# A change to a kernel

A Trainium2 kernel in raw Bass. Each change is traced through the code before it is run; then its result is given, and at the end why.

## The inputs

From the reference program:

~~~python
D_MODEL = 1024
BATCH = 1
SEQ = 256
DEPTH = 1
N_MIXERS = 3
N_LAYERS_A = len(range(0, DEPTH, N_MIXERS))
N_LAYERS_B = len(range(1, DEPTH, N_MIXERS))
N_LAYERS_C = len(range(2, DEPTH, N_MIXERS))
DEEPNORM_ALPHA = (2.0 * DEPTH) ** 0.25
DEEPNORM_BETA = (8.0 * DEPTH) ** -0.25
LN_EPS = 1e-5
A_HEADS = 8
A_HEAD_DIM = D_MODEL // A_HEADS
MOBA_BLOCK = 256
MOBA_TOPK = 3
MOBA_Q_CHUNK = 16
REL_BUCKETS = 32
REL_MAX_DIST = 128
B_GROUPS = 8
B_WIDTH = 2 * D_MODEL
B_CHUNK = 128
C_HEADS = 4
C_KEY_DIM = D_MODEL // 2
C_VAL_DIM = D_MODEL
C_DK = C_KEY_DIM // C_HEADS
C_DV = C_VAL_DIM // C_HEADS
C_GATE_RANK = 16
C_GATE_NORMALIZER = 16.0
C_CHUNK = 64
C_IN_WIDTH = 2 * C_KEY_DIM + 2 * C_VAL_DIM + C_GATE_RANK
N_EXPERTS = 32
TOP_K = 4
D_EXPERT = D_MODEL
SWIGLU_LIMIT = 7.0
SWIGLU_ALPHA = 1.702
MOE_ROW_BLOCK = 128
MIX_WIDTH = D_MODEL
HGRN_WIDTH = MIX_WIDTH // 2
HGRN_HEADS = 4
HGRN_HEAD_DIM = HGRN_WIDTH // HGRN_HEADS
CONV_WIDTH = MIX_WIDTH - HGRN_WIDTH
CONV_K = 3
def setup_inputs(seed=0):
    out = dict(first_inputs(seed))
    for name, value in second_inputs(seed + 1).items():
        if name != "x":
            out[name + "_2"] = value
    return out
def setup_inputs(seed=0):
    import zlib
    import numpy as np
    out = dict(_drawn_inputs(seed))
    spreads = {}
    factors = {'moe_b_gate_up': 8.0, 'moe_b_down': 7.851, 'hgrn_norm_g_2': 2.713}
    for name, (base, spread) in spreads.items():
        noise = np.random.default_rng([zlib.crc32(name.encode()), seed]).standard_normal(out[name].shape)
        drawn = base * np.exp(spread * noise) if base else spread * noise
        out[name] = __import__('jax').numpy.asarray(drawn.astype(out[name].dtype))
    for name, factor in factors.items():
        out[name] = (out[name] * factor).astype(out[name].dtype)
    return out
~~~

## The kernel

This version passes the check below. Parts that the changes do not touch are left out, as marked.

~~~python
from contextlib import ExitStack
import numpy as np
import concourse.bass as bass
from concourse import mybir
P = 128
T, D = 256, 1024
NT = T // P
KC = D // P
H = 8
N_EXP, TOPK, FE = 32, 4, 1024
CAP = 64
EXTRA = T * TOPK // (CAP + 1)
EXTRA_AFTER = 8
RESIDUAL_AT = 24
HG = 4
CB = 4
FF = 2816
FB = FF // P
UPG = FB // 2
LEVELS = (1, 2, 4, 8, 16, 32, 64)
ALPHA = 2.0 ** 0.25
LN_EPS, RMS_EPS = 1e-5, 1e-6
# ... lines 23 to 25 left out
SLOT = 4096
SLOTS = 9
PIECES_E = 6
SPLIT_X, SCRATCH, W2_FIRST, SPLIT_FIRST, SPLIT_LAST = 0, 1, 3, 6, 8
W2_PLACES = 6
SPLITS = 3
IN_PIECES = 14
PAIRS = H // 2
IN_PARTS = 3 * PAIRS
HALF = SLOT // 2
# ... lines 36 to 39 left out
UP, DOWN, PIECES = IN2 + IN_PIECES, IN2 + IN_PIECES + FB, IN2 + IN_PIECES + FB + FB // 2
# ... lines 41 to 78 left out
def build(nc, x, xT, rel_bias, a_w_in, a_w_out, ln_g, ln_b, w_router, b_router, w_gu, b_gu, w_down, b_down,
# ... lines 80 to 83 left out
    with ExitStack() as ctx:
        def sb(name, shape, start, dt=f32):
            return nc.alloc_sbuf_tensor_at(name, shape, dt, offset=SBUF_BASE + 4 * start)
        def sem(name):
            return ctx.enter_context(nc.semaphore(name))
        f32r = mybir.dt.float32r
        ring = sb("ring", [P, SLOTS * SLOT], 0)
        x_hi, x_lo = (sb(n, [P, KC, T], SPLIT_X * SLOT + j * KC * T, f32r) for j, n in enumerate(("x_hi", "x_lo")))
        w_hi, w_lo = (sb(n, [P, SPLITS, HALF], SPLIT_FIRST * SLOT + j * SPLITS * HALF, f32r)
                      for j, n in enumerate(("w_hi", "w_lo")))
        arena = sb("arena", [P, 13720], SLOTS * SLOT)
        cst = sb("cst", [P, CONSTS], SLOTS * SLOT + 13720)
        vrow_a = sb("vrow_a", [P, P], SLOTS * SLOT + 13720 + CONSTS)
        vrow_b = sb("vrow_b", [36, P], SLOTS * SLOT + 13720 + CONSTS + P)
        vcol = sb("vcol", [P, 164], SLOTS * SLOT + 13720 + CONSTS + 2 * P)
        bank = [ctx.enter_context(nc.psum_tensor(f"bank{b}", [P, 512], f32)) for b in range(8)]
        def const(name, rows=P):
            return cst[0:rows, _C[name][0]:_C[name][1]]
        def at(start, *dims, rows=P):
            size = int(np.prod(dims))
            v = arena[0:rows, start:start + size]
            if len(dims) == 2:
                v = v.rearrange("p (a b) -> p a b", a=dims[0])
            if len(dims) == 3:
                v = v.rearrange("p (a b c) -> p a b c", a=dims[0], b=dims[1])
            return v
        def slot(s, a):
# ... lines 111 to 116 stand in the diff
        qT = at(2048, H, T)
        kT = at(4096, H, T)
        v_tok = at(6144, NT, D)
        bias = at(8192, H, T)
        prob = at(11264, 2, 3 * P)
        probT = at(12032, 2, 3 * P)
        OUT_BANKS = (4, 6, 5, 0)
        o_hi, o_lo = (sb(n, [P, H, T], SLOTS * SLOT + start, f32r) for n, start in (("o_hi", 2048), ("o_lo", 4096)))
# ... lines 125 to 133 left out
        row_g = at(8192, D)
        row_b = at(9216, D)
# ... lines 136 to 176 left out
        x2 = at(0, NT, D)
# ... lines 178 to 188 left out
        ss2 = at(11300, 16)
        sq_sum = at(11316, 16)
        post_g = at(11340, D)
        post_b = at(12364, D)
        def scratch(start, *dims):
            start += SCRATCH * SLOT
            v = ring[:, start:start + int(np.prod(dims))]
            return v.rearrange("p (a b) -> p a b", a=dims[0]) if len(dims) == 2 else v
        zl = scratch(0, HG, T)
        kl = scratch(1024, HG, T)
        ql = scratch(2048, HG, T)
        o_tok = scratch(0, NT, 512)
        att = scratch(3072, 8, P)
        att2 = scratch(4096, HG, P)
        lev = scratch(4608, 1 + len(LEVELS), P)
# ... lines 204 to 214 stand in the diff
        attn_w = [sem(f"attn_w{s}") for s in range(8)]
        a_out_in = [sem(f"a_out_in{s}") for s in range(2)]
        hi_ready, lo_ready, piece_used = sem("hi_ready"), sem("lo_ready"), sem("piece_used")
        first_hi, first_lo = sem("first_hi"), sem("first_lo")
        a_hi_ready, a_lo_ready = sem("a_hi_ready"), sem("a_lo_ready")
        ring_in = [sem(f"ring_in{s}") for s in range(SLOTS)]
# ... lines 221 to 250 left out
        var_ready, rough_ready = sem("var_ready"), sem("rough_ready")
# ... lines 252 to 258 left out
        gb_ready, gc_ready, ch_read, conv_ready = sem("gb_ready"), sem("gc_ready"), sem("ch_read"), sem("conv_ready")
        dec_ready, z_ready, ql_ready = sem("dec_ready"), sem("z_ready"), sem("ql_ready")
        lv_ps, lv_ready, o2_ps, o2_sq, o2_ready = (sem("lv_ps"), sem("lv_ready"), sem("o2_ps"), sem("o2_sq"),
                                                   sem("o2_ready"))
        mT_ps, mT_ready, mix_ps, mix_sq, x3_ready = (sem("mT_ps"), sem("mT_ready"), sem("mix_ps"), sem("mix_sq"),
# ... lines 264 to 270 stand in the diff
        EXTRA_ACT = dict(xe=1, xeT=2, sig=3, actT=4, selgT=5, y=6)
        EXTRA_PE = dict(xe=1, xeT=2, gate_up=6, actT=7, selgT=8, down=10, done=11)
        EXTRA_FROM = 2
        def step_of(steps, k, name):
            return k * max(steps.values()) + steps[name]
        def extra_item(k):
            return k * EXTRA_PE["done"] + EXTRA_FROM
# ... lines 278 to 286 left out
        def w2_place(pos, size=HALF):
            start = W2_FIRST * SLOT + pos % W2_PLACES * HALF
            return ring[:, start:start + size]
# ... lines 290 to 332 left out
        def _(sp):
            for j in range(2):
                part = slice(j * HALF // 2, (j + 1) * HALF // 2)
                sp.dma_start(at(0, 2 * D)[:, part], xT[:, part]).then_inc(xb_in if j else xa_in, 16)
                sp.dma_start(a_place(0)[:, part], a_w_in[0, :, part]).then_inc(attn_w[0] if j else first_in, 16)
            for p in range(1, 8):
                sp.dma_start(a_place(p), a_w_in[p, :, :]).then_inc(attn_w[p % 8], 16)
                if p == 1:
                    sp.dma_start(cst[:, :], consts[:, :]).then_inc(rest_in, 16)
            sp.wait_ge(xT_lo, 2)
            sp.dma_start(x_tok, x.rearrange("(t p) d -> p t d", p=P)).then_inc(x_in, 16)
            for p in range(8, IN_PARTS):
                sp.wait_ge(lo_ready, max(p - 7, p - A_PLACES + 1))
                sp.dma_start(a_place(p), a_w_in[p, :, :]).then_inc(attn_w[p % 8], 16)
            def a_free(s):
                return min(2 * (s - A_FIRST) + 2, IN_PARTS) if s != A_FIRST else IN_PARTS
            for g in range(2):
                sp.wait_ge(lo_ready, a_free(A_OUT[g]))
                sp.dma_start(slot(A_OUT[g], 4), a_w_out[g * 512:(g + 1) * 512, :].rearrange("(c p) n -> p c n", p=P)
                             ).then_inc(a_out_in[g], 16)
            def load_piece(n):
                src, row0, a = expert_piece(n % PIECES_E)
                sp.dma_start(slot(n % SLOTS, a),
                             src[n // PIECES_E, row0:row0 + a * P, :].rearrange("(p c) n -> p c n", p=P)
                             ).then_inc(ring_in[n % SLOTS], 16)
            for n in (4, 5, A_FIRST):
                sp.wait_ge(lo_ready, a_free(n))
                load_piece(n)
            for g in range(2):
                sp.wait_ge(lo_ready, OUT1 + 2 * g + 2)
                load_piece(A_OUT[g])
            sp.wait_ge(out_ps, NT)
# ... lines 365 to 368 left out
            for n in range(SLOTS, first_late):
                sp.wait_ge(piece_done, n - SLOTS + 1)
                load_piece(n)
            sp.wait_ge(items_ready, 1)
            n_extra = sp.value_load(item_exp[0:1, EXTRA:EXTRA + 1], min_val=0, max_val=EXTRA)
            with sp.Fori(0, EXTRA) as i:
                with sp.If(i < n_extra):
                    e = sp.value_load(item_exp[0:1, bass.ds(i, 1)], min_val=0, max_val=N_EXP - 1)
                    sp.wait_ge(extra_pe, extra_item(i))
                    for s in range(PIECES_E):
                        src, row0, a = expert_piece(s)
                        sp.dma_start(slot((first_late + s) % SLOTS, a),
                                     src[bass.ds(e, 1), row0:row0 + a * P, :].rearrange("o (p c) n -> p (o c) n", p=P)
                                     ).then_inc(extra_in, 16)
            sp.wait_ge(extra_pe, extra_item(n_extra) - 1)
            for n in range(first_late, N_EXP * PIECES_E):
                sp.wait_ge(piece_done, n - SLOTS + 1)
                load_piece(n)
            def wait_used(pos):
                if pos < 0:
                    sp.wait_ge(piece_done, place_free(W2_FIRST + pos % W2_PLACES // 2))
                elif pos < OUT2_POS:
                    sp.wait_ge(lo_ready, IN2 + pos + 1)
                elif pos < UP_POS:
                    sp.wait_ge(mix_ps, 3 + (pos - OUT2_POS) // 2)
                else:
                    sp.wait_ge(lo_ready, UP + pos - UP_POS + 1)
            for pos, dst, src in w2_loads:
                if OUT2_POS <= pos < UP_POS:
                    wait_used(pos + 1 - W2_PLACES)
# ... lines 399 to 408 stand in the diff
            pool.dma_start(behind_sb, behind[:, :]).then_inc(rel_in, 16)
            pool.dma_start(relb_sb, rel_bias[:, :]).then_inc(rel_in, 16)
            fc = ffn_conv.rearrange("j (f p) -> (j f) p", p=P)
            pool.dma_start(vrow_a[:, :], fc[0:P, :]).then_inc(vrow_in, 16)
            pool.dma_start(vrow_b[0:4, :], fc[P:132, :]).then_inc(vrow_in, 16)
# ... lines 414 to 424 left out
            pool.dma_start(row_g, row(ln_g[0, :], D)).then_inc(ln0_in, 16)
            pool.dma_start(row_b, row(ln_b[0, :], D)).then_inc(ln0_in, 16)
# ... lines 427 to 437 left out
            pool.dma_start(row_g, row(ln_g[1, :], D)).then_inc(ln1_in, 16)
            pool.dma_start(row_b, row(ln_b[1, :], D)).then_inc(ln1_in, 16)
            pool.wait_ge(moe_done, NT)
            pool.dma_start(lev, levels[:, :, :]).then_inc(lev_in, 16)
            pool.wait_ge(x2_ready, NT)
# ... lines 443 to 454 stand in the diff
            def turn(dst, src, rows=P):
                return pe.transpose(dst, src, ident[0:rows, 0:rows])
            def product(p, dst, tokens_stationary=False, fresh=0):
                pe.wait_ge(*((first_lo, 1) if p == 0 else (lo_ready, p + 1)))
                hi, lo = (v[:, p % SPLITS, :].rearrange("p (c n) -> p c n", c=KC) for v in (w_hi, w_lo))
                for j in range(2):
                    part = slice(j * P, (j + 1) * P)
                    for c in range(KC):
                        if p == 0 and j == 0 and c == KC // 2:
                            pe.wait_ge(xT_lo, 2)
                            pe.wait_ge(lo_ready, 1)
                        if fresh and j == 0:
                            pe.wait_ge(hT_hi, fresh * KC - KC + c + 1)
                            pe.wait_ge(hT_lo, fresh * KC - KC + c + 1)
                        for n, (w, a) in enumerate(((hi, x_hi), (hi, x_lo), (lo, x_hi))):
                            lhs, rhs = (a[:, c, part], w[:, c, :]) if tokens_stationary else (w[:, c, part], a[:, c, :])
                            last = mm(dst[:, j * T:(j + 1) * T], lhs, rhs, start=c == 0 and n == 0,
                                      stop=c == KC - 1 and n == 2)
# ... lines 473 to 503 left out
            for r in range(IN_PARTS):
                j, part = r // 3, r % 3
                if r >= 3:
                    pe.wait_ge(*((proj_dve, j) if part == 1 else (proj_act, 2 * j - (part == 0))))
                for half, last in enumerate(product(IN1 + r, bank[4 + part], part == 2)):
                    if half:
                        last.then_inc(proj_ps, 1)
                    elif r == 0:
                        pe.wait_ge(rel_in, 48)
                        mm(bank[7][0:H, :], relb_sb, bucket_sb, start=True, stop=True).then_inc(rel_ps, 1)
# ... lines 514 to 542 left out
            def out_part(q, t):
                pe.wait_ge(lo_ready, OUT1 + q + 1)
                for h in (2 * q, 2 * q + 1):
                    hi, lo = (like(v, OUT1 + q)[:, h % 2, :] for v in (w_hi, w_lo))
                    a_hi, a_lo = (v[:, h, t * P:(t + 1) * P] for v in (o_hi, o_lo))
                    for g in range(2):
                        cols = slice(g * 512, (g + 1) * 512)
# ... lines 550 to 592 left out
            mm(bank[0][:, N_EXP:2 * N_EXP], before, chosen[:, 1, :], start=False, stop=True).then_inc(rank_ps, 1)
# ... lines 594 to 647 left out
            for i in range(N_EXP):
# ... lines 649 to 653 left out
                for s in range(4):
                    n = PIECES_E * i + s
                    pe.wait_ge(ring_in[n % SLOTS], 16 * (n // SLOTS + 1))
                    gate_up(s, slot(n % SLOTS, 2)).then_inc(piece_done, 1)
# ... lines 658 to 692 left out
                for s in range(2):
                    n = PIECES_E * i + 4 + s
                    pe.wait_ge(ring_in[n % SLOTS], 16 * (n // SLOTS + 1))
                    down_e(s, slot(n % SLOTS, 4)).then_inc(piece_done, 1)
                if i == 0:
# ... lines 698 to 700 left out
                    mm(bank[4][:, 3:4], const("incl", N_EXP), blocks, start=True, stop=True).then_inc(span_ps, 1)
                if pause:
# ... lines 703 to 708 left out
                    with pe.Fori(0, EXTRA) as k:
                        with pe.If(k < n_extra):
# ... lines 711 to 718 left out
                            for s in range(4):
                                gate_up(s, slot((PIECES_E * (EXTRA_AFTER + 1) + s) % SLOTS, 2)).then_inc(extra_pe, 1)
# ... lines 721 to 746 left out
            def turn_tokens(src, ready, ps):
# ... lines 748 to 750 left out
                pe.wait_ge(*ready(0))
# ... lines 752 to 754 left out
                pe.wait_ge(*ready(1))
                for b in range(4):
                    half(b, 0, 1)
                    half(b, 1, 1).then_inc(ps, 1)
            turn_tokens(xn, lambda t: (xn_ready, t + 1), hT_ps)
            for r in range(8):
                if r < 4:
                    pe.wait_ge(hT_lo, min(KC, 2 * r + 2))
# ... lines 763 to 780 left out
            done = 0
# ... lines 782 to 805 left out
            def mix(t, g, chunks):
                w = w2_place(OUT2_POS + 2 * g, SLOT).rearrange("p (c n) -> p c n", c=KC)
                for c in chunks:
                    lhs = mixT[:, c, t * P:(t + 1) * P] if c < HG else gb[:, c - HG, t * P:(t + 1) * P]
                    last = mm(bank[2 + 2 * t + g][:, :], lhs, w[:, c, :], start=c == HG, stop=c == HG - 1)
                return last
            pe.wait_ge(conv_ready, CB)
            for g in range(2):
                pe.wait_ge(w2_in[(OUT2_POS + 2 * g) % W2_PLACES], w2_count[OUT2_POS + 2 * g])
                for t in range(NT):
                    mix(t, g, range(HG, KC))
# ... lines 817 to 821 left out
                        last = turn(bank[6 + g][:, j * T + t * P:j * T + (t + 1) * P],
                                    o_tok[:, t, h * P:(h + 1) * P])
                last.then_inc(mT_ps, 1)
            pe.wait_ge(mT_ready, 4)
            for t in range(NT):
# ... lines 827 to 833 stand in the diff
                if f >= 2:
                    pe.wait_ge(up_ready, f - 1)
# ... lines 836 to 864 stand in the diff
            copy = nc.scalar.copy
            activate = nc.scalar.activation
            log_exp = "natural_log_exp_and_others"
            nc.scalar.preload_act_table_set(log_exp)
# ... lines 869 to 875 stand in the diff
                if SPLITS <= p < OUT1 + SPLITS:
                    act.wait_ge(proj_ps, p - SPLITS + 1)
                elif p == OUT1 + SPLITS:
                    act.wait_ge(proj_ps, IN_PARTS)
                elif IN2 <= p < IN2 + SPLITS:
                    act.wait_ge(piece_done, place_free(SPLIT_LAST))
                elif IN2 + SPLITS <= p < UP + SPLITS:
                    act.wait_ge(r2_ps, p - IN2 - SPLITS + 1)
                elif UP + SPLITS <= p < DOWN + SPLITS:
                    act.wait_ge(up_ps, p - UP - SPLITS + 1)
                elif p >= DOWN + SPLITS:
                    act.wait_ge(piece_used, p - DOWN - SPLITS + 1)
                copy(like(w_hi, p), pieces[p][2]).then_inc(hi_ready, 1)
            def evict_hi(first, gain):
                for c in range(KC):
                    if c % 2 == 0:
                        act.wait_ge(hT_ps, first + c // 2 + 1)
                    activate(x_hi[:, c, :], bank[c // 2][:, c % 2 * T:(c % 2 + 1) * T], ACT.Copy,
                             scale=vcol[:, gain + c:gain + c + 1]).then_inc(hT_hi, 1)
# ... lines 895 to 899 left out
            for j in range(2):
                act.wait_ge(xb_in if j else xa_in, 16)
                chunks = slice(j * KC // 2, (j + 1) * KC // 2)
                copy(x_hi[:, chunks, :], x_feat[:, chunks, :]).then_inc(xT_hi, 1)
# ... lines 904 to 906 left out
            def exps(h):
# ... lines 908 to 912 left out
                activate(p[:, P:3 * P], s[:, P:3 * P], ACT.Exp, bias=neg_max[:, h, 1:2],
                         accum_out=prob_sum[:, h, 1:2]).then_inc(exp_ready, 1)
            def take_probs(h):
# ... lines 916 to 918 left out
                copy(probT[:, h % 2, :], bank[2 + h % 2][:, 0:3 * P]).then_inc(pt_ready, 1)
            def take_values(j):
                act.wait_ge(o_ps, j + 1)
                copy(o_hi[:, 2 * j:2 * j + 2, :], bank[7][:, :].rearrange("p (h n) -> p h n", h=2)).then_inc(o_half, 1)
            for r in range(IN_PARTS):
                j, part = r // 3, r % 3
                act.wait_ge(proj_ps, r + 1)
                src = bank[4 + part][:, :].rearrange("p (c n) -> p c n", c=2)
                if part == 0:
                    activate(qT[:, 2 * j:2 * j + 2, :], src, ACT.Copy, scale=float(P) ** -0.5).then_inc(proj_act, 1)
                if part == 2:
                    copy(v_tok[:, :, j * 256:(j + 1) * 256], src).then_inc(proj_act, 1)
# ... lines 931 to 965 left out
            copy(xe, bank[2][:, :]).then_inc(xe_ready, 1)
            act.wait_ge(xeT_ps, 1)
            copy(xe_rows, bank[2][:, :]).then_inc(xeT_ready, 1)
            for i in range(N_EXP):
                act.wait_ge(hg_ready, i + 1)
                activate(sig, hg, ACT.Sigmoid, scale=SWI_ALPHA).then_inc(sig_ready, 1)
                pause = i == EXTRA_AFTER
                if i + 1 < N_EXP and not pause:
                    act.wait_ge(xe_ps, i + 2)
                    copy(xe, bank[2][:, :]).then_inc(xe_ready, 1)
                act.wait_ge(actT_ps, i + 1)
                copy(act_rows, bank[3][:, :]).then_inc(actT_ready, 1)
                if i + 1 < N_EXP and not pause:
                    act.wait_ge(xeT_ps, i + 2)
                    copy(xe_rows, bank[2][:, :]).then_inc(xeT_ready, 1)
                act.wait_ge(selgT_ps, i + 1)
                copy(gate_rows, bank[0][:, 0:T]).then_inc(selgT_ready, 1)
                act.wait_ge(piece_done, PIECES_E * (i + 1))
                copy(y_item, bank[3][:, :]).then_inc(y_ready, 1)
                if pause:
                    act.wait_ge(items_ready, 1)
                    n_extra = act.value_load(item_exp[0:1, EXTRA:EXTRA + 1], min_val=0, max_val=EXTRA)
                    with act.Fori(0, EXTRA) as k:
                        with act.If(k < n_extra):
                            act.wait_ge(extra_pe, step_of(EXTRA_PE, k, "xe") + EXTRA_FROM)
                            copy(xe, bank[2][:, :]).then_inc(extra_act, 1)
                            act.wait_ge(extra_pe, step_of(EXTRA_PE, k, "xeT") + EXTRA_FROM)
                            copy(xe_rows, bank[2][:, :]).then_inc(extra_act, 1)
                            act.wait_ge(extra_dve, step_of(EXTRA_DVE, k, "hg"))
                            activate(sig, hg, ACT.Sigmoid, scale=SWI_ALPHA).then_inc(extra_act, 1)
                            act.wait_ge(extra_pe, step_of(EXTRA_PE, k, "actT") + EXTRA_FROM)
                            copy(act_rows, bank[3][:, :]).then_inc(extra_act, 1)
                            act.wait_ge(extra_pe, step_of(EXTRA_PE, k, "selgT") + EXTRA_FROM)
                            copy(gate_rows, bank[0][:, 0:T]).then_inc(extra_act, 1)
                            act.wait_ge(extra_pe, step_of(EXTRA_PE, k, "down") + EXTRA_FROM)
                            copy(y_item, bank[3][:, :]).then_inc(extra_act, 1)
                    act.wait_ge(xe_ps, i + 2)
                    copy(xe, bank[2][:, :]).then_inc(xe_ready, 1)
                    act.wait_ge(xeT_ps, i + 2)
                    copy(xe_rows, bank[2][:, :]).then_inc(xeT_ready, 1)
            def squares_at(start, size):
                return at(6160 + start, size)
# ... lines 1008 to 1012 left out
            for t in range(NT):
                act.wait_ge(x2_ready, t + 1)
                activate(squares_at(t * D, D), x2[:, t, :], ACT.Square, accum_out=ss[:, t:t + 1]).then_inc(x_sq, 1)
# ... lines 1016 to 1018 left out
            for b in range(2):
# ... lines 1020 to 1022 left out
                activate(z, bank[b][:, :], ACT.Abs).then_inc(f_abs, 1)
                act.wait_ge(f_abs, b + 1)
                link(activate(z, z, ACT.Exp, scale=-1.0))
                activate(z, z, ACT.Ln, bias=1.0).then_inc(f_log, 1)
            for b in range(2):
                act.wait_ge(lfm_ready, b + 1)
                z = k2[:, 2 * b:2 * b + 2, :]
                activate(z, z, ACT.Exp).then_inc(k_ready, 1)
# ... lines 1031 to 1037 left out
            for b in range(2):
                split_hi(IN2 + 7 + b)
                act.wait_ge(r2_ps, 4 + b + 1)
                copy(v2[:, :, b * 256:(b + 1) * 256], both_tiles(4 + b)).then_inc(v_ready, 1)
            for b in range(2):
                split_hi(IN2 + 9 + b)
                act.wait_ge(r2_ps, 6 + b + 1)
                activate(sg2[:, :, b * 256:(b + 1) * 256], both_tiles(6 + b), ACT.Sigmoid).then_inc(g_sig, 1)
            def decay(n):
                act.wait_ge(dec_ready, n + 1)
                activate(zl, zl, ACT.Exp).then_inc(z_ready, 1)
            def take(r, b, dst, done):
                act.wait_ge(r2_ps, r + 1)
                copy(dst[:, 2 * (b % 2):2 * (b % 2) + 2, :].rearrange("p c n -> p (c n)"), bank[b][:, :]
                     ).then_inc(done, 1)
# ... lines 1053 to 1058 left out
            split_hi(IN2 + 13)
# ... lines 1060 to 1062 left out
            split_hi(UP)
# ... lines 1064 to 1067 left out
            for t in range(NT):
                for h in range(HG):
                    last = activate(kl[:, h, t * P:(t + 1) * P], bank[t][:, h * P:(h + 1) * P], ACT.Square,
                                    accum_out=ss[:, 2 + t * HG + h:3 + t * HG + h])
            last.then_inc(o2_sq, 1)
            rough_root(6)
            for g in range(2):
                act.wait_ge(mT_ps, g + 1)
                for j in range(2):
# ... lines 1077 to 1109 stand in the diff
                u = up_sb[:, f % 2, :].rearrange("p (g n) -> p g n", g=2)
                for g in range(2):
                    col = 2 * 2 * FB + g * FB + f
                    last = activate(cv[:, f % 2, g * T:(g + 1) * T], bank[4 + f % 2][:, g * T:(g + 1) * T], ACT.Copy,
                                    scale=vcol[:, col:col + 1])
                last.then_inc(cv_tap, 1)
                copy(u[:, :, 2:T + 2], bank[4 + f % 2][:, :].rearrange("p (g n) -> p g n", g=2)
# ... lines 1117 to 1132 stand in the diff
            link = Link(dve, dve_step)
            tt, ts, stt = dve.tensor_tensor, dve.tensor_scalar, dve.scalar_tensor_tensor
            def split_lo(p):
                dve.wait_ge(hi_ready, p + 1)
                tt(like(w_lo, p), pieces[p][2], like(w_hi, p).bitcast(f32), ALU.subtract).then_inc(lo_ready, 1)
            def evict_lo(first, gain):
                for c in range(KC):
                    if c % 2 == 0:
                        dve.wait_ge(hT_hi, first + c + 2)
                    stt(x_lo[:, c, :], bank[c // 2][:, c % 2 * T:(c % 2 + 1) * T], vcol[:, gain + c:gain + c + 1],
                        x_hi[:, c, :].bitcast(f32), ALU.mult, ALU.subtract).then_inc(hT_lo, 1)
            def split_first(j):
                dve.wait_ge(*((hi_ready, 1) if j else (first_hi, 1)))
                chunks = slice(j * KC // 2, (j + 1) * KC // 2)
                tt(like(w_lo, 0)[:, chunks, :], pieces[0][2][:, chunks, :], like(w_hi, 0)[:, chunks, :].bitcast(f32),
                   ALU.subtract).then_inc(*((lo_ready, 1) if j else (first_lo, 1)))
            for j in range(2):
                dve.wait_ge(xT_hi, j + 1)
                chunks = slice(j * KC // 2, (j + 1) * KC // 2)
                tt(x_lo[:, chunks, :], x_feat[:, chunks, :], x_hi[:, chunks, :].bitcast(f32), ALU.subtract).then_inc(xT_lo, 1)
                split_first(j)
            dve.wait_ge(rel_ps, 1)
            tt(rel_tab, bank[7][0:H, :], behind_sb, ALU.add).then_inc(rel_ready, 1)
# ... lines 1156 to 1165 left out
            def normalise(h):
# ... lines 1167 to 1170 left out
                ts(p[:, P:3 * P], p[:, P:3 * P], prob_inv[:, h, 1:2], None, ALU.mult).then_inc(prob_ready, 1)
            def take_values(j):
                dve.wait_ge(o_half, j + 1)
                tt(o_lo[:, 2 * j:2 * j + 2, :], bank[7][:, :].rearrange("p (h n) -> p h n", h=2),
                   o_hi[:, 2 * j:2 * j + 2, :].bitcast(f32), ALU.subtract).then_inc(o_ready, 1)
            for r in range(IN_PARTS):
                j, part = r // 3, r % 3
                if part == 1:
                    dve.wait_ge(proj_ps, r + 1)
                    dve.tensor_copy(kT[:, 2 * j:2 * j + 2, :], bank[4 + part][:, :].rearrange("p (c n) -> p c n", c=2)
# ... lines 1181 to 1183 left out
                elif part == 1 and j >= 2:
                    take_values(j - 1)
                split_lo(r + SPLITS)
                if r == 2 or part == 1 and j:
# ... lines 1188 to 1192 left out
            split_lo(OUT1 + SPLITS)
            take_values(PAIRS - 1)
            def root_of(n, src, scale, eps):
                c, k = roots[n]
                ts(variance[:, c:c + k], src, scale, eps, ALU.mult, ALU.add).then_inc(var_ready, 1)
            def refine(n):
# ... lines 1199 to 1207 stand in the diff
                root_of(n, src, scale, eps)
                return refine(n)
            dve.wait_ge(ln0_in, 32)
            dve.wait_ge(x_in, 16)
            for t in range(NT):
                dve.wait_ge(out_ps, t + 1)
                for g in range(2):
                    cols = slice(g * 512, (g + 1) * 512)
                    last = stt(h1[:, t, cols], x_tok[:, t, cols], ALPHA, bank[OUT_BANKS[2 * g + t]][:, :], ALU.mult, ALU.add)
# ... lines 1217 to 1225 left out
                r = refine(t)
                link(stt(h1[:, t, :], h1[:, t, :], moments[:, t, 0:1], row_g, ALU.subtract, ALU.mult))
                stt(h1[:, t, :], h1[:, t, :], r, row_b, ALU.mult, ALU.add).then_inc(h1_ready, 1)
# ... lines 1229 to 1235 left out
            ts(gate_s, top8[:, :, 0], -1.0, None, ALU.mult).then_inc(top_ready, 1)
# ... lines 1237 to 1256 left out
            def select_bias(i):
                ts(bias_sel, ones[0:64, 0:CAP], const("own")[0:64, i:i + 1], None, ALU.mult).then_inc(bsel_ready, 1)
# ... lines 1259 to 1266 left out
            ts(place, place, -FAR, None, ALU.add).then_inc(place_ready, 1)
# ... lines 1268 to 1274 left out
            for i in range(N_EXP):
                pause = i == EXTRA_AFTER
                if i == 0:
# ... lines 1278 to 1280 left out
                    dve.tensor_reduce(blocks, over, AX.X, ALU.add).then_inc(blocks_ready, 1)
# ... lines 1282 to 1284 left out
                if i == 1:
                    dve.wait_ge(span_ps, 1)
                    ts(alpha_i, ident, ALPHA, None, ALU.mult).then_inc(alpha_ready, 1)
# ... lines 1288 to 1291 left out
                    stt(owner, const("item"), span[:, 1:2], from_first, ALU.is_lt, ALU.mult).then_inc(owner_ready, 1)
# ... lines 1293 to 1306 left out
                ts(hg, bank[0][:, :], SWI_LIMIT, None, ALU.min).then_inc(hg_ready, 1)
                ts(hu, bank[1][:, :], SWI_LIMIT, -SWI_LIMIT, ALU.min, ALU.max).then_inc(hu_ready, 1)
# ... lines 1309 to 1311 left out
                stt(hu, hu, 1.0, hg, ALU.add, ALU.mult).then_inc(prod_ready, 1)
                dve.wait_ge(prod_ready, i + 1)
                dve.wait_ge(sig_ready, i + 1)
                tt(act_e.rearrange("p c n -> p (c n)"), hu, sig, ALU.mult).then_inc(act_ready, 1)
                if pause:
                    dve.wait_ge(selgT_ps, i + 1)
                    n_extra = dve.value_load(item_exp[0:1, EXTRA:EXTRA + 1], min_val=0, max_val=EXTRA)
                    with dve.Fori(0, EXTRA) as k:
                        with dve.If(k < n_extra):
# ... lines 1321 to 1332 left out
                            ts(hg, bank[0][:, :], SWI_LIMIT, None, ALU.min).then_inc(extra_dve, 1)
                            ts(hu, bank[1][:, :], SWI_LIMIT, -SWI_LIMIT, ALU.min, ALU.max).then_inc(extra_dve, 1)
                            dve.wait_ge(extra_dve, step_of(EXTRA_DVE, k, "hu"))
                            stt(hu, hu, 1.0, hg, ALU.add, ALU.mult).then_inc(extra_dve, 1)
                            dve.wait_ge(extra_dve, step_of(EXTRA_DVE, k, "prod"))
                            dve.wait_ge(extra_act, step_of(EXTRA_ACT, k, "sig"))
                            tt(act_e.rearrange("p c n -> p (c n)"), hu, sig, ALU.mult).then_inc(extra_dve, 1)
# ... lines 1340 to 1351 left out
            for t in range(NT):
                r = refine(2 + t)
                for g in range(2):
                    cols = slice(g * 512, (g + 1) * 512)
# ... lines 1356 to 1361 left out
                stt(x2[:, t, :], x2[:, t, :], r, row_b, ALU.mult, ALU.add).then_inc(x2_ready, 1)
            for t in range(NT):
# ... lines 1364 to 1367 left out
                ts(xn[:, t, :], x2[:, t, :], r, None, ALU.mult).then_inc(xn_ready, 1)
# ... lines 1369 to 1376 left out
            for b in range(2):
                dve.wait_ge(f_log, b + 1)
                cols = slice(2 * b, 2 * b + 2)
                dst = lf[:, cols, :].rearrange("p c n -> p (c n)")
# ... lines 1381 to 1392 left out
            def decays(n):
                src, dst = squares(cum if LEVELS[n] < 64 else cum2, n), squares(zl, n)
# ... lines 1395 to 1397 left out
                tt(dst[:, :, m:2 * m], src[:, :, m:2 * m], mid, ALU.subtract).then_inc(dec_ready, 1)
            decays(0)
            split_lo(IN2 + 5)
            for b in range(2):
                dve.wait_ge(q_sig, b + 1)
                cols = slice(2 * b, 2 * b + 2)
                stt(q2[:, cols, :].rearrange("p c n -> p (c n)"), bank[2 + b][:, :], float(P) ** -0.5,
                    kl[:, cols, :].rearrange("p c n -> p (c n)"), ALU.mult, ALU.mult).then_inc(q_ready, 1)
# ... lines 1406 to 1408 left out
            for b in range(2):
                dve.wait_ge(g_sig, b + 1)
                half = sg2[:, :, b * 256:(b + 1) * 256]
                tt(half, half, bank[6 + b][:, :].rearrange("p (t n) -> p t n", t=NT), ALU.mult).then_inc(g_ready, 1)
# ... lines 1413 to 1447 left out
            tt(ql[:, :, P:T], q2[:, :, P:T], zl[:, :, P:T], ALU.mult).then_inc(ql_ready, 1)
# ... lines 1449 to 1451 left out
            for b in range(2):
                dve.wait_ge(r2_ps, 12 + b + 1)
                cols = slice(2 * b, 2 * b + 2)
# ... lines 1455 to 1459 left out
            for j in range(3):
                for c in range(CB):
                    w = vcol[:, 148 + j * CB + c:149 + j * CB + c]
                    if j == 0:
                        last = ts(gc[:, c, :], cm[:, c, 0:T], w, None, ALU.mult)
                    else:
                        last = stt(gc[:, c, :], cm[:, c, j:j + T], w, gc[:, c, :], ALU.mult, ALU.add)
                link(last)
            for c in range(CB):
                tt(gb[:, c, :], gb[:, c, :], gc[:, c, :], ALU.mult).then_inc(conv_ready, 1)
            dve.wait_ge(o2_sq, 1)
            dve.wait_ge(g_ready, 2)
            r = root(6, ss[:, 2:10], 1.0 / P, RMS_EPS)
            for t in range(NT):
                for h in range(HG):
                    cols = slice(h * P, (h + 1) * P)
# ... lines 1476 to 1512 stand in the diff
                u = up_sb[:, f % 2, :].rearrange("p (g n) -> p g n", g=2)
                y = cv[:, f % 2, :].rearrange("p (g n) -> p g n", g=2)
                for j in range(2):
                    for g in range(2):
                        col = j * 2 * FB + g * FB + f
                        last = stt(y[:, g, :], u[:, g, j:j + T], vcol[:, col:col + 1], y[:, g, :], ALU.mult, ALU.add)
# ... lines 1519 to 1533 stand in the diff
         "post_ffn_g_2")
_WHOLE = ("rel_bias", "a_w_in", "w_in_2", "ffn_w_up_2")
def by_feature(x):
    return np.ascontiguousarray(x.T.reshape(KC, P, T).transpose(1, 0, 2).reshape(P, KC * T))
def by_piece(w):
    return np.ascontiguousarray(w[0].reshape(KC, P, IN_PIECES, 256).transpose(2, 1, 0, 3).reshape(IN_PIECES, P, HALF))
def by_gate(w):
    parts = w[0].reshape(KC, P, 2, FB, P).transpose(3, 1, 0, 2, 4)
    return np.ascontiguousarray(parts.reshape(FB, P, HALF))
def by_pair(w):
    parts = w[0].reshape(KC, P, 3, PAIRS, 256).transpose(3, 2, 1, 0, 4)
# ... lines 1545 to 1567 left out
~~~

## The check

Each version is built for the chip and then run in the instruction-level simulator with its race detector on. The run must end, and the outputs must be finite and agree with the reference within bounds. A version can fail by a data race, a semaphore race, a deadlock, NaN or inf, wrong values, a read of memory that it has not written, or a refusal by the build. The simulator fills memory that was never written with NaN and refuses most reads of bytes that still belong to an earlier tile.

## Change 1, to the kernel above

~~~diff
--- before.py
+++ after.py
@@ -111,6 +111,7 @@
             return ring[:, s * SLOT:(s + 1) * SLOT].rearrange("p (a b) -> p a b", a=a)
         ident, ones = const("ident"), const("ones")
         roots = [(n, 1) for n in range(6)] + [(6, 2 * HG)] + [(n + 7, 1) for n in range(7, 13)]
+        summed = [D if n >= 7 else 1 for n in range(13)]
         variance, inv_root, newton = at(13612, 24), at(13636, 24), at(13660, 24)
         x_tok = at(0, NT, D)
         x_feat = at(0, KC, T)
@@ -204,11 +205,15 @@
         gb = scratch(5632, CB, T)
         mixT = scratch(6656, HG, T)
         x3 = at(4112, NT, D)
-        aT = scratch(0, FB, T)
+        a_hi = sb("a_hi", [P, FB, T], SCRATCH * SLOT, f32r)
+        a_lo = [sb(n, [P, k, T], SLOTS * SLOT + start, f32r) for n, k, start in (("a_lo0", 16, 0), ("a_lo1", FB - 16, 6160))]
+        a32 = at(7696, 2, T)
         up_sb = scratch(5632, 2, 2 * (T + 2))
         cv = scratch(6664, 2, 2 * T)
         sgt = at(10400, 2, T)
-        y_out = at(2048, NT, D)
+        y_out = at(8208, NT, D)
+        def a_lo_of(f):
+            return a_lo[f // 16][:, f % 16, :]
         first_in, rest_in = sem("first_in"), sem("rest_in")
         xa_in, xb_in = sem("xa_in"), sem("xb_in")
         x_in, rel_in, vrow_in = sem("x_in"), sem("rel_in"), sem("vrow_in")
@@ -264,7 +269,7 @@
                                                      sem("x3_ready"))
         x_sq, up_ps, up_ready, up_sig, a_ready = (sem("x_sq"), sem("up_ps"), sem("up_ready"), sem("up_sig"),
                                                   sem("a_ready"))
-        cv_ready, cv_tap, a_prod = sem("cv_ready"), sem("cv_tap"), sem("a_prod")
+        cv_ready, cv_tap = sem("cv_ready"), sem("cv_tap")
         down_ps, down_sq, y_done, out_done = sem("down_ps"), sem("down_sq"), sem("y_done"), sem("out_done")
         dve_step, act_step = sem("dve_step"), sem("act_step")
         EXTRA_DVE = dict(sel=1, bias=2, selg=3, hg=4, hu=5, prod=6, act=7)
@@ -399,10 +404,11 @@
                 else:
                     wait_used(pos - W2_PLACES)
                 sp.dma_start(dst, src).then_inc(w2_in[pos % W2_PLACES], 16)
-            for t in range(NT):
-                sp.wait_ge(y_done, t + 1)
-                sp.dma_start(out[t * P:(t + 1) * P, :], y_out[:, t, :]).then_inc(out_done, 16)
-            sp.wait_ge(out_done, 16 * NT)
+            for n in range(2 * NT):
+                t, cols = n // 2, slice(n % 2 * 512, (n % 2 + 1) * 512)
+                sp.wait_ge(y_done, n + 1)
+                sp.dma_start(out[t * P:(t + 1) * P, cols], y_out[:, t, cols]).then_inc(out_done, 16)
+            sp.wait_ge(out_done, 16 * 2 * NT)
         @block.gpsimd
         def _(pool):
             pool.dma_start(bucket_sb, buckets[:, :]).then_inc(rel_in, 16)
@@ -443,12 +449,10 @@
             pool.dma_start(post_g, row(post_mix_g, D)).then_inc(post_in, 16)
             pool.dma_start(post_b, row(post_ffn_g, D)).then_inc(post_in, 16)
             for f in range(FB):
-                pool.wait_ge(cv_ready, f + 1)
-                y = cv[:, f % 2, :].rearrange("p (g n) -> p g n", g=2)
-                pool.tensor_tensor(aT[:, f, :], y[:, 1, :], y[:, 0, :], ALU.mult).then_inc(a_prod, 1)
-                pool.wait_ge(a_prod, f + 1)
                 pool.wait_ge(up_sig, f + 1)
-                pool.tensor_tensor(aT[:, f, :], aT[:, f, :], sgt[:, f % 2, :], ALU.mult).then_inc(a_ready, 1)
+                if f >= 2:
+                    pool.wait_ge(a_lo_ready, f - 1)
+                pool.tensor_tensor(a32[:, f % 2, :], cv[:, f % 2, T:2 * T], sgt[:, f % 2, :], ALU.mult).then_inc(a_ready, 1)
         @block.tensor
         def _(pe):
             mm = pe.matmul
@@ -827,7 +831,7 @@
                 for g in range(2):
                     mix(t, g, range(HG)).then_inc(mix_ps, 1)
             repeat(6, 6)
-            pe.wait_ge(x3_ready, NT)
+            pe.wait_ge(x3_ready, 2 * NT)
             repeat(6, 3)
             turn_tokens(xn, lambda t: (xn_ready, NT + t + 1), hT_ps)
             for f in range(FB):
@@ -836,29 +840,31 @@
                 for last in product(UP + f, bank[4 + f % 2], fresh=2 * (f == 0)):
                     pass
                 last.then_inc(up_ps, 1)
-            def down(c, t):
+            def down(c, t, g):
                 n = (DOWN + c // 2) % SPLITS
-                hi, lo = (v[:, n, (c % 2) * D:(c % 2 + 1) * D] for v in (w_hi, w_lo))
+                hi, lo = (v[:, n, (c % 2) * D + g * 512:(c % 2) * D + (g + 1) * 512] for v in (w_hi, w_lo))
                 part = slice(t * P, (t + 1) * P)
-                a_hi, a_lo = x_hi[:, c % KC, part], x_lo[:, c % KC, part]
+                a, b = a_hi[:, c, part], a_lo_of(c)[:, part]
+                for k, (x, w) in enumerate(((a, hi), (a, lo), (b, hi))):
+                    last = mm(bank[2 * t + g][:, :], x, w, start=c == 0 and k == 0, stop=c == FB - 1 and k == 2)
+                return last
+            together = FB // 2 - SPLITS
+            for p in range(together):
+                pe.wait_ge(lo_ready, DOWN + p + 1)
+                pe.wait_ge(a_lo_ready, 2 * p + 2)
+                for c in (2 * p, 2 * p + 1):
+                    for t in range(NT):
+                        for g in range(2):
+                            last = down(c, t, g)
+                last.then_inc(piece_used, 1)
+            for t in range(NT):
                 for g in range(2):
-                    cols = slice(g * 512, (g + 1) * 512)
-                    for k, (a, w) in enumerate(((a_hi, hi), (a_hi, lo), (a_lo, hi))):
-                        last = mm(bank[2 * t + g][:, :], a, w[:, cols], start=c == 0 and k == 0,
-                                  stop=c == FB - 1 and k == 2)
-                return last
-            for p in range(FB // 2):
-                pe.wait_ge(lo_ready, DOWN + p + 1)
-                pe.wait_ge(a_lo_ready, p + 1)
-                if p < FB // 2 - 1:
-                    for c in (2 * p, 2 * p + 1):
-                        for t in range(NT):
-                            last = down(c, t)
-                    last.then_inc(piece_used, 1)
-                else:
-                    for t in range(NT):
-                        down(2 * p, t)
-                        down(2 * p + 1, t).then_inc(down_ps, 1)
+                    for p in range(together, FB // 2):
+                        pe.wait_ge(lo_ready, DOWN + p + 1)
+                        pe.wait_ge(a_lo_ready, 2 * p + 2)
+                        for c in (2 * p, 2 * p + 1):
+                            last = down(c, t, g)
+                    last.then_inc(down_ps, 1)
         @block.scalar
         def _(act):
             link = Link(act, act_step)
@@ -869,7 +875,7 @@
             def rough_root(n):
                 c, k = roots[n]
                 act.wait_ge(var_ready, n + 1)
-                link(activate(inv_root[:, c:c + k], variance[:, c:c + k], ACT.Ln))
+                link(activate(inv_root[:, c:c + k], variance[:, c:c + k], ACT.Ln, scale=1.0 / summed[n]))
                 activate(inv_root[:, c:c + k], inv_root[:, c:c + k], ACT.Exp, scale=-0.5).then_inc(rough_ready, 1)
             def split_hi(p):
                 act.wait_ge(pieces[p][0], pieces[p][1])
@@ -1077,33 +1083,28 @@
                     h = 2 * g + j
                     activate(mixT[:, h, :], bank[6 + g][:, j * T:(j + 1) * T], ACT.Copy,
                              scale=vcol[:, 160 + h:161 + h]).then_inc(mT_ready, 1)
-            def squares_of(t, banks, done):
+            def squares_of(t, banks, ps, junk, done):
                 for g, b in enumerate(banks):
                     n = 2 * t + g
-                    activate(squares_at(n * 512, 512), bank[b][:, :], ACT.Square, accum_out=ss2[:, n:n + 1]).then_inc(done, 1)
-            for t in range(NT):
-                act.wait_ge(mix_ps, 2 * t + 2)
-                squares_of(t, (2 + 2 * t, 3 + 2 * t), mix_sq)
+                    act.wait_ge(ps, n + 1)
+                    activate(junk(n * 512, 512), bank[b][:, :], ACT.Square, accum_out=ss2[:, n:n + 1]).then_inc(done, 1)
+            split_hi(UP + 1)
+            for t in range(NT):
+                squares_of(t, (2 + 2 * t, 3 + 2 * t), mix_ps, squares_at, mix_sq)
                 rough_root(7 + 2 * t)
-                act.wait_ge(x3_ready, t + 1)
+                act.wait_ge(x3_ready, 2 * t + 2)
                 activate(squares_at(2 * D + t * D, D), x3[:, t, :], ACT.Square, accum_out=ss2[:, 4 + t:5 + t]).then_inc(x_sq, 1)
                 rough_root(8 + 2 * t)
-            split_hi(UP + 1)
             evict_hi(4, 140)
             split_hi(UP + 2)
             def sigmoid_gate(f):
                 act.wait_ge(cv_ready, f + 1)
-                activate(sgt[:, f % 2, :], cv[:, f % 2, 0:T], ACT.Sigmoid).then_inc(up_sig, 1)
-            def split_a_hi(p):
-                act.wait_ge(a_ready, 2 * p + 2)
-                if p == 0:
-                    act.wait_ge(up_ps, FB)
-                q = 2 * (p % 4)
-                copy(x_hi[:, q:q + 2, :], aT[:, 2 * p:2 * p + 2, :]).then_inc(a_hi_ready, 1)
+                activate(sgt[:, f % 2, :], cv[:, f % 2, 0:T], ACT.Silu).then_inc(up_sig, 1)
+            def split_a_hi(f):
+                act.wait_ge(a_ready, f + 1)
+                copy(a_hi[:, f, :], a32[:, f % 2, :]).then_inc(a_hi_ready, 1)
             for f in range(FB):
                 act.wait_ge(up_ps, f + 1)
-                if f == FB - 1:
-                    split_a_hi(0)
                 split_hi(UP + f + SPLITS)
                 if f >= 2:
                     act.wait_ge(a_ready, f - 1)
@@ -1117,16 +1118,17 @@
                      ).then_inc(up_ready, 1)
                 if f >= 1:
                     sigmoid_gate(f - 1)
-            split_a_hi(1)
+                if f >= 2:
+                    split_a_hi(f - 2)
             sigmoid_gate(FB - 1)
-            for p in range(2, FB // 2):
-                if p + 1 < FB // 2:
-                    split_hi(DOWN + p + 1)
-                split_a_hi(p)
+            split_a_hi(FB - 2)
+            split_hi(DOWN + SPLITS)
+            split_a_hi(FB - 1)
+            for p in range(SPLITS + 1, FB // 2):
+                split_hi(DOWN + p)
             nc.scalar.preload_act_table_set(log_exp)
             for t in range(NT):
-                act.wait_ge(down_ps, t + 1)
-                squares_of(t, (2 * t, 2 * t + 1), down_sq)
+                squares_of(t, (2 * t, 2 * t + 1), down_ps, lambda start, size: scratch(5632 + start, size), down_sq)
                 rough_root(11 + t)
         @block.vector
         def _(dve):
@@ -1199,9 +1201,12 @@
                 c, k = roots[n]
                 v, y, w = (a[:, c:c + k] for a in (variance, inv_root, newton))
                 dve.wait_ge(rough_ready, n + 1)
-                link(tt(w, y, y, ALU.mult))
-                link(tt(w, w, v, ALU.mult))
-                link(ts(w, w, -0.5, 1.5, ALU.mult, ALU.add))
+                if k == 1:
+                    link(stt(w, y, v, y, ALU.mult, ALU.mult))
+                else:
+                    link(tt(w, y, y, ALU.mult))
+                    link(tt(w, w, v, ALU.mult))
+                link(ts(w, w, -0.5 / summed[n], 1.5, ALU.mult, ALU.add))
                 link(tt(y, y, w, ALU.mult))
                 return y
             def root(n, src, scale, eps):
@@ -1476,37 +1481,39 @@
                     last = stt(o_tok[:, t, cols], bank[t][:, cols], r[:, t * HG + h:t * HG + h + 1],
                                sg2[:, t, cols], ALU.mult, ALU.mult)
             last.then_inc(o2_ready, 1)
-            def rms_residual(n, t, sums, banks, gain, base, dst, ready):
-                link(tt(sq_sum[:, t:t + 1], sums[0], sums[1], ALU.add))
-                r = root(n, sq_sum[:, t:t + 1], 1.0 / D, RMS_EPS)
-                for g in range(2):
-                    cols = slice(g * 512, (g + 1) * 512)
-                    last = stt(dst[:, t, cols], bank[banks[g]][:, :], r, gain[:, cols],
-                               ALU.mult, ALU.mult)
+            def rms_residual(n, t, ps, done, banks, gain, base, dst, ready):
+                halves = [slice(g * 512, (g + 1) * 512) for g in range(2)]
+                for g, cols in enumerate(halves):
+                    dve.wait_ge(ps, 2 * t + g + 1)
+                    last = tt(dst[:, t, cols], bank[banks[g]][:, :], gain[:, cols], ALU.mult)
                 link(last)
-                tt(dst[:, t, :], dst[:, t, :], base[:, t, :], ALU.add).then_inc(ready, 1)
+                dve.wait_ge(done, 2 * t + 2)
+                c = roots[n][0]
+                ts(variance[:, c:c + 1], ss2[:, 2 * t:2 * t + 1], ss2[:, 2 * t + 1:2 * t + 2], D * RMS_EPS, ALU.add, ALU.add
+                   ).then_inc(var_ready, 1)
+                r = refine(n)
+                for cols in halves:
+                    stt(dst[:, t, cols], dst[:, t, cols], r, base[:, t, cols], ALU.mult, ALU.add).then_inc(ready, 1)
+            split_lo(UP + 1)
             dve.wait_ge(post_in, 32)
             for t in range(NT):
-                dve.wait_ge(mix_sq, 2 * t + 2)
-                rms_residual(7 + 2 * t, t, (ss2[:, 2 * t:2 * t + 1], ss2[:, 2 * t + 1:2 * t + 2]), (2 + 2 * t, 3 + 2 * t), post_g,
-                             x2, x3, x3_ready)
+                rms_residual(7 + 2 * t, t, mix_ps, mix_sq, (2 + 2 * t, 3 + 2 * t), post_g, x2, x3, x3_ready)
                 dve.wait_ge(x_sq, NT + t + 1)
-                r = root(8 + 2 * t, ss2[:, 4 + t:5 + t], 1.0 / D, RMS_EPS)
+                c = roots[8 + 2 * t][0]
+                ts(variance[:, c:c + 1], ss2[:, 4 + t:5 + t], D * RMS_EPS, None, ALU.add).then_inc(var_ready, 1)
+                r = refine(8 + 2 * t)
                 ts(xn[:, t, :], x3[:, t, :], r, None, ALU.mult).then_inc(xn_ready, 1)
-            split_lo(UP + 1)
             evict_lo(KC, 140)
             split_lo(UP + 2)
             for b in range(2):
                 u = up_sb[:, b, :].rearrange("p (g n) -> p g n", g=2)
                 link(dve.memset(u[:, :, 0:2], 0.0))
-            def split_a_lo(p):
-                dve.wait_ge(a_hi_ready, p + 1)
-                q = 2 * (p % 4)
-                tt(x_lo[:, q:q + 2, :], aT[:, 2 * p:2 * p + 2, :], x_hi[:, q:q + 2, :].bitcast(f32), ALU.subtract
-                   ).then_inc(a_lo_ready, 1)
+            def split_a_lo(f):
+                dve.wait_ge(a_hi_ready, f + 1)
+                tt(a_lo_of(f), a32[:, f % 2, :], a_hi[:, f, :].bitcast(f32), ALU.subtract).then_inc(a_lo_ready, 1)
             for f in range(FB):
-                if f == FB - 1:
-                    split_a_lo(0)
+                if f >= 3:
+                    split_a_lo(f - 3)
                 split_lo(UP + f + SPLITS)
                 dve.wait_ge(cv_tap, f + 1)
                 dve.wait_ge(up_ready, f + 1)
@@ -1519,15 +1526,14 @@
                     if j == 0:
                         link(last)
                 last.then_inc(cv_ready, 1)
-            split_a_lo(1)
-            for p in range(2, FB // 2):
-                if p + 1 < FB // 2:
-                    split_lo(DOWN + p + 1)
-                split_a_lo(p)
-            for t in range(NT):
-                dve.wait_ge(down_sq, 2 * t + 2)
-                rms_residual(11 + t, t, (ss2[:, 2 * t:2 * t + 1], ss2[:, 2 * t + 1:2 * t + 2]), (2 * t, 2 * t + 1), post_b, x3,
-                             y_out, y_done)
+            split_a_lo(FB - 3)
+            split_a_lo(FB - 2)
+            split_lo(DOWN + SPLITS)
+            split_a_lo(FB - 1)
+            for p in range(SPLITS + 1, FB // 2):
+                split_lo(DOWN + p)
+            for t in range(NT):
+                rms_residual(11 + t, t, down_ps, down_sq, (2 * t, 2 * t + 1), post_b, x3, y_out, y_done)
 _USED = ("x", "rel_bias", "a_w_in", "a_w_out", "ln_g", "ln_b", "moe_w_router", "moe_b_router", "moe_w_gate_up",
          "moe_b_gate_up", "moe_w_down", "moe_b_down", "w_in_2", "w_out_2", "conv_w_2", "ffn_w_up_2",
          "ffn_conv_w_2", "ffn_w_down_2", "hgrn_norm_g_2", "pre_mix_g_2", "post_mix_g_2", "pre_ffn_g_2",
~~~

### Trace

1. The hunks, in order.
- `summed` gives 1 for roots 0 to 6 and D for roots 7 to 12.
- `a_hi` (ring), `a_lo` (two arena parts) and `a32` replace `aT`. `y_out` moves from 2048 to 8208.
- `a_prod` goes.
- The output leaves as four half-row DMAs on `y_done`.
- Pool makes one product per f into `a32`.
- PE waits `x3_ready` 4. `down` takes g, with 8 pieces run together and 3 run per bank.
- ACT: `rough_root` scale, `squares_of` with a wait per bank, Silu, and `split_a_hi` per f.
- DVE: a fused Newton step, a rewritten `rms_residual`, and `split_a_lo` per f.

2. Ring space. `a_hi` has 22*256 = 5632 floats at scratch 0..5632. `up_sb` is 5632..6664 and `cv` is 6664..7688. The final junk is `scratch(5632 + start, size)` with start 0, 512, 1024, 1536, so 5632..7680. Could that overwrite live `cv`? ACT's `split_a_hi(21)` waited `a_ready` 22, so pool's last read of `cv` is over. DVE's last `up_sb` read precedes `cv_ready` 22, which `sigmoid_gate(21)` waited for. The junk is safe.

3. Arena space. `a_lo0` is 0..4096, `x3` is 4112..6160, `a_lo1` is 6160..7696, `a32` is 7696..8208, `y_out` is 8208..10256, and `sgt` starts at 10400. They are disjoint. The ACT junk of the mix phase covers 6160..10256. DVE waited `mix_sq` and `x_sq` before `a_lo1` and `y_out`. Pool reaches `a32` through `up_sig`, which follows `cv_ready`, which follows those waits. `x2` (0..2048) was last read by DVE itself, and DVE's `x_sq` wait after that read follows ACT's wait for `x3_ready` 4. The line placing `xn` is left out. PE's transposes of `xn` precede `hT_ps`, then `hT_hi`, then DVE's `evict_lo`, so an `xn` under `a_lo0` would be finished with.

4. The f loop. f=0: `cv_ready` 1, then `sgt`, `up_sig` 1, and pool writes `a32[0]`. f=2: pool waits `a_lo_ready` 1, given by `split_a_lo(0)` at DVE trip 3. That waits `a_hi_ready` 1, given at the end of ACT trip 2 after `a_ready` 1. Does trip 2 of ACT need pool's item 2? No, it needs only `a_ready` 1. f=10: pool waits 9, so `split_a_lo(8)` at DVE trip 11, which needs `split_a_hi(8)` of ACT trip 10. f=21: pool waits 20, given by `split_a_lo(19)` after the loop. There is no cycle. Overwriting `cv[f % 2]` still waits `a_ready` f-1, and pool now reads it in that same single instruction.

5. Down pieces. `together` = 11-3 = 8. The loop splits up to UP+24 = DOWN+2, and the tail splits DOWN+3 to DOWN+10. `split_hi(DOWN+10)` waits `piece_used` 8, exactly what p=0..7 supplies. `split_hi(DOWN+3)` waits 1, and PE needs `a_lo_ready` 2 and `lo_ready` DOWN+1 for it, both already given. DOWN+8 to DOWN+10 stay in their three places for four bank passes. Each bank gets start at c=0,k=0 and stop at c=21,k=2. `down_ps` reaches 4.

6. Arithmetic. The variance is now sum + D*eps. The rough root takes Ln(v/1024), and the Newton step takes y*v*y times -0.5/1024, plus 1.5. That equals the old formula. In `stt(w, y, v, y)` the scalar is a one-column operand, hence k == 1. Silu(gate)*up equals the former gate*sigmoid*up. Silu is in the Trainium skill's list of ScalarE functions. `ts` with one pointer scalar and one immediate does not put two dtypes among pointer scalars.

7. Counts. `x3_ready` rises twice per t: ACT waits 2 and 4, PE waits 4. `y_done` rises 4 times and the four DMAs wait 1 to 4. `out_done` is 64. `var_ready` stays one per root, in the order 7, 8, 9, 10, 11, 12 on both engines.

8. The moved UP+1 split. Its ring load has position UP_POS+1, whose place was last held by position OUT2_POS-1, freed through `lo_ready`. UP+2 needs `mix_ps` 3, and it is still split after the mix. Nothing new waits in a ring.

9. PSUM reads in the new `rms_residual`. DVE does `dve.wait_ge(ps, 2 * t + g + 1)` and at once `tt(dst[:, t, cols], bank[banks[g]][:, :], gain[:, cols], ALU.mult)`. ACT does `act.wait_ge(ps, n + 1)` with n = 2t+g, then `activate(junk(n * 512, 512), bank[b][:, :], ACT.Square, ...)`. For t=0, g=0 both wait `mix_ps` 1 and both read bank 2 over all 128 partitions. What orders them? The DVE wait on `done` (`mix_sq` 2) stands after both multiplies, and ACT waits nothing that DVE signals between. Before the change `dve.wait_ge(mix_sq, 2 * t + 2)` stood ahead of the PSUM reads, and it is removed.

10. Could earlier waits keep them apart? `split_lo(UP + 1)` needs `hi_ready` from ACT's `split_hi(UP + 1)`, and that only aligns the two engines just before the reads. For t=1 DVE comes after `x_sq` 1, yet ACT goes on to bank 4 as DVE normalises `xn` and reads bank 4. At the end, `down_ps` 1 releases ACT and DVE together on bank 0, then 2 on bank 1, 3 on bank 2 and 4 on bank 3. PE meanwhile writes other banks, so the pair at fault is ACT with DVE only.

11. The Trainium skill's PSUM page says any two different engines among TensorE, ScalarE and VectorE on one bank and quadrant collide, a ScalarE read against a VectorE read included, with wrong data to the readers. It is also a bank conflict that no semaphore orders. Whether the detector counts read against read is the remaining doubt. In the printed old lines the ACT and DVE reads of one bank are separated by semaphores such as `hT_hi`, `o_half`, `q_sig`, `g_sig`, `o2_sq`, `mix_sq` and `down_sq`.

12. Weighing. Space, counts, the f loop and the arithmetic close. The unordered ACT and DVE reads of bank 2 at `mix_ps` 1 come first, and recur on banks 0 to 3 at `down_ps`. The forecast is a PSUM bank conflict, with a pass possible if the detector ignores two reads.

Verdict before the run: it fails with a data race (chance of passing: 42 in 100).

### Result

The version failed with a data race.

~~~text
PsumBankConflict: PSUM bank conflict (core 0): Activation READ(bank2) and the earlier DVE READ(bank2) both use PSUM bank 2, partitions 0-31, and nothing orders them: the earlier instruction is DVE instruction #532 and engine Activation is only synchronized with DVE instructions through #530.
Prior Instruction I-8968 : DVE TensorTensor wait:S[mix_ps]>=1 out=[dt.float32@arena_54_set+4112:[[13720, 128], [1, 512]]] in=[dt.float32@bank2_set:[[512, 128], [1, 512]], dt.float32@arena_54_set+11340:[[13720, 128], [1, 512]]] op=AluOpType.mult 
Current Instruction I-7589 : ACT Activation wait:S[mix_ps]>=1 out=[dt.float32@arena_54_set+6160:[[13720, 128], [1, 512]], dt.float32@arena_54_set+11300:[[13720, 128], [1, 1]]] in=[dt.float32@bank2_set:[[512, 128], [1, 512]], 0, 1, 0] func=ActivationFunctionType.Square  update:S[mix_sq]++1
~~~

## Trying a fix

Step 9 found this: the message's DVE #532 TensorTensor and the ACT Square both wait `mix_ps` >= 1 and read bank 2, and ACT knows DVE only through #530. The DVE multiply must wait for each bank's `done` count, which covers `down_ps` too.

~~~diff
--- before.py
+++ after.py
@@ -1485,5 +1485,5 @@
                 halves = [slice(g * 512, (g + 1) * 512) for g in range(2)]
                 for g, cols in enumerate(halves):
-                    dve.wait_ge(ps, 2 * t + g + 1)
+                    dve.wait_ge(done, 2 * t + g + 1)
                     last = tt(dst[:, t, cols], bank[banks[g]][:, :], gain[:, cols], ALU.mult)
                 link(last)
~~~

ACT raises `done` once per bank after its Square, so DVE reads each bank only when ACT has left it, in the mix phase and on banks 0 to 3 at the end. ACT waits `var_ready` only after both squares, so no cycle appears, and `ps` is still implied through ACT. No count or address changes. The remaining risk is a fault hidden in the later f loop, the Silu table or the new `down` order, none of which the message shows as reached. Chance of passing: 83 in 100.

The patched version passed the check.

The run confirms that waiting on `done` per bank orders the DVE multiply behind the ACT Square, in simulation and not on a chip. The patch cures the fault and adds no more order than one bank needs. It gives up only the two reads of the same bank at once; ACT may still square the second bank while DVE multiplies the first. In `rms_residual` the argument `ps` and the later `dve.wait_ge(done, 2 * t + 2)` become idle; `squares_of` still waits on its own `ps`.

## Why change 1 failed

The Trainium skill's PSUM page gives the rule: two engines on one bank and quadrant must be ordered, reads included. It measured a ScalarE read with a VectorE read raising `PSUM_COLLISION` with wrong data, so on a chip the values can be wrong when the two reads overlap, and nothing in the changed code keeps them apart. Before the change, `dve.wait_ge(mix_sq, 2 * t + 2)` and its `down_sq` counterpart stood ahead of the DVE reads.

The trace in hindsight. The forecast was right, and step 9 decided it. One detail in step 10 is false: "For t=1 DVE comes after `x_sq` 1". The line `dve.wait_ge(x_sq, NT + t + 1)` at t=0 waits for 3, since two increments came from the squares of `x2`. The conclusion there survives, because ACT still goes on to bank 4 unordered. The result settles the doubt in steps 11 and 12: the detector does count a read against a read. Step 8 rested on left-out definitions such as those of `UP_POS` and `w2_loads`, and the place of `xn` in step 3 on a left-out line. The patched version keeps those parts unchanged and passed with them.

To carry over. When a change moves a wait to let one engine start earlier on a PSUM bank, check that some semaphore still orders it against every other engine's access, reads included, to the same quadrants of that bank. A wait of both engines on the same producer does not order them.
